# A change to a kernel

A Trainium2 kernel in Tile. Each change is traced through the code before it is run; then its result is given, and at the end why.

## The inputs

From the reference program:

~~~python
D_MODEL = 1024
BATCH = 1
SEQ = 512
DEPTH = 2
DEC_BATCH = 8
DEC_SEQ = 8
PAST_LEN = 4096
PAGE_SIZE = 128
GLA_H = 4
GLA_DK = 32
GLA_DV = 64
GLA_WIDTH = GLA_H * GLA_DV
GLA_GATE_RANK = 16
GLA_GATE_TEMP = 16.0
GLA_CHUNK = 16
RET_H = 4
RET_DK = 64
RET_DV = 64
RET_WIDTH = RET_H * RET_DV
RET_CHUNK = 64
ROPE_BASE = 10000.0
SSD_H = 8
SSD_P = 64
SSD_WIDTH = SSD_H * SSD_P
SSD_G = 2
SSD_N = 64
SSD_CONV_W = 4
SSD_CONV_DIM = SSD_WIDTH + 2 * SSD_G * SSD_N
SSD_CHUNK = 64
D_MIX = GLA_WIDTH + RET_WIDTH + SSD_WIDTH
MOE_GROUPS = 4
MOE_PER_GROUP = 4
MOE_EXPERTS = MOE_GROUPS * MOE_PER_GROUP
MOE_TOPK = 2
MOE_FF = 256
ALPHA = (2 * DEPTH) ** 0.25
BETA = (8 * DEPTH) ** -0.25
EPS = 1e-5
IN_WIDTHS = (GLA_H * GLA_DK, GLA_H * GLA_DK, GLA_WIDTH, GLA_GATE_RANK, GLA_WIDTH,
             RET_H * RET_DK, RET_H * RET_DK, RET_WIDTH, RET_WIDTH,
             SSD_WIDTH, SSD_CONV_DIM, SSD_H)
N_IN = sum(IN_WIDTHS)
kernel_name = 'hymba_gla_ret_ssd_hmoe_step'
~~~

The reference program's inputs, by name, type and shape:

~~~text
x_prompt: float32 [1, 512, 1024]
x_sample: float32 [8, 8, 1024]
c_prompt: float32 [1, 1024]
c_sample: float32 [8, 1024]
state_gla: float32 [2, 8, 4, 32, 64]
state_ret: float32 [2, 8, 4, 64, 64]
state_ssd: float32 [2, 8, 8, 64, 64]
state_conv: float32 [2, 8, 3, 768]
w_ada: float32 [2, 1024, 6144]
b_ada: float32 [2, 6144]
w_in: float32 [2, 1024, 3096]
gla_w_gate: float32 [2, 16, 128]
gla_b_gate: float32 [2, 128]
gla_norm: float32 [2, 256]
ret_norm: float32 [2, 256]
ssd_conv_w: float32 [2, 4, 768]
ssd_conv_b: float32 [2, 768]
ssd_dt_bias: float32 [2, 8]
ssd_a_log: float32 [2, 8]
ssd_d: float32 [2, 8]
ssd_norm: float32 [2, 512]
w_out: float32 [2, 1024, 1024]
ln1_g: float32 [2, 1024]
ln1_b: float32 [2, 1024]
moe_w_group: float32 [2, 1024, 4]
moe_b_group: float32 [2, 4]
moe_w_expert: float32 [2, 1024, 16]
moe_b_expert: float32 [2, 16]
moe_w1: float32 [2, 16, 1024, 256]
moe_w3: float32 [2, 16, 1024, 256]
moe_w2: float32 [2, 16, 256, 1024]
ln2_g: float32 [2, 1024]
ln2_b: float32 [2, 1024]
~~~

## The kernel

This version passes the check below. Parts that the changes do not touch are left out, as marked.

~~~python
import math
from contextlib import ExitStack, nullcontext
import numpy as np
import concourse.bass as bass
import concourse.tile as tile
from concourse import mybir
F32 = mybir.dt.float32
F32R = mybir.dt.float32r
I32 = mybir.dt.int32
AF = mybir.ActivationFunctionType
ALU = mybir.AluOpType
AX = mybir.AxisListType
PSUM = bass.MemoryType.PSUM
DRAM = bass.MemoryType.DRAM
L = 2
D = 1024
# ... lines 17 to 19 left out
T = 576
NT = 5
NB = 8
ALPHA = (2 * L) ** 0.25
EPS = 1e-5
NE = 16
NX = 4
NBLK = 3 * NE + NX
# ... lines 28 to 32 left out
def _tables():
# ... lines 34 to 47 left out
    for half in (64, 32, 16, 8):
# ... lines 49 to 51 left out
        lev.append(np.where(right, (j > ref) & (j <= i), (j > i) & (j <= ref)))
# ... lines 53 to 83 left out
    offs, n = {}, 0
    for k, v in cols.items():
        offs[k] = (n, v.shape[1])
        n += v.shape[1]
    const = np.concatenate(list(cols.values()), 1)
    half = 32
    inv = (10000.0 ** (-np.arange(half) / half)).astype(np.float32)
    pos = np.zeros((5, 128), np.float32)
    step = np.zeros((5, 128))
    for t in range(4):
        pos[t] = np.arange(128) + 128 * t
        step[t] = np.arange(128)
    pos[4, :64] = 4096 + np.arange(64) % 8
    step[4, :64] = np.arange(64) % 8
    ang = (pos[:, :, None] * inv[None, None, :]).astype(np.float32).astype(np.float64)
    sc = np.zeros((5, 128, 8))
    for h in range(4):
        sc[:, :, h] = gam[h] ** (step + 1)
        sc[:, :, 4 + h] = gam[h] ** (-(step + 1)) * 0.125
    cs = np.cos(ang)[:, :, None, :] * sc[:, :, :, None]
    sn = np.sin(ang)[:, :, None, :] * sc[:, :, :, None]
    rope = np.stack([cs, sn], 0).transpose(2, 0, 1, 3, 4).astype(np.float32)
    return const, offs, np.ascontiguousarray(rope)
_CONST, _OFFS, _ROPE = _tables()
def build(nc, tc, a, dbg=None):
    with ExitStack() as ctx:
        _body(nc, tc, a, ctx, dbg)
def _body(nc, tc, a, ctx, dbg):
    pe, dve, act, pool, sp = nc.tensor, nc.vector, nc.scalar, nc.gpsimd, nc.sync
    def mkpool(stack, name, bufs=1, **kw):
        if kw.get("space") is None:
            kw["reuse_waits"] = "tile"
        return stack.enter_context(tc.tile_pool(name=name, bufs=bufs, **kw))
    cpool = mkpool(ctx, "const")
    psp = mkpool(ctx, "ps", 5, space=PSUM)
    psx = mkpool(ctx, "psx", 2, space=PSUM)
    pap = mkpool(ctx, "pa", 1, space=PSUM)
    wraw = mkpool(ctx, "wraw", 3)
    wsp = mkpool(ctx, "wsp", 2)
    lp = mkpool(ctx, "lay", 1)
    dp = mkpool(ctx, "dram", 1, space=DRAM)
    turns, held = [0], []
    def ps(cols=512, pl=None):
        if pl is None:
            turns[0] += 1
            pl = psx if turns[0] % 7 > 4 and not held else psp
        return pl.tile([128, cols], F32, name="ps", tag="ps")
    def dump(name, ap):
        if dbg is not None and name in dbg:
            sp.dma_start(a["dbg_" + name], ap)
    nres = _OFFS["iota384"][0]
    cst = cpool.tile([128, nres], F32, name="cst")
    sp.dma_start(cst, a["consts"][:, 0:nres])
    def C(name, shape=None):
        o, n = _OFFS[name]
        v = cst[:, o:o + n]
        if shape:
            v = v.rearrange(shape[0], **shape[1])
        return v
    ident, U, SL, ones = C("ident"), C("U"), C("SL"), C("ones")
    hbuf = dp.tile([T, D], F32, name="hbuf")
    ybuf = dp.tile([1024 + T, D], F32, name="ybuf")
    xdr = dp.tile([T, D], F32, name="xdr")
    mrow = [dp.tile([256, 512], F32, name=f"mrow{l}") for l in range(L)]
    sc_ = cpool.tile([128, KD, 32], F32, name="scond")
    with ExitStack() as st:
        cp = mkpool(st, "cond")
        cT = cp.tile([128, KD, 9], F32, name="cT")
        sp.dma_start(cT, a["cT"])
        ch = cp.tile([128, KD, 9], F32, name="ch")
        pool.memset(sc_, 0.0)
        dve.tensor_scalar(ch, cT, 0.5, None, op0=ALU.mult)
        act.activation(cT, ch, AF.Tanh)
        dve.scalar_tensor_tensor(sc_[:, :, 0:9], cT, 1.0, ch, op0=ALU.add, op1=ALU.mult)
    modT = {}
    feat = {}
    mod = {}
    def ada_group(l, g):
        for _ in ada_steps(l, g):
            pass
    def ada_steps(l, g):
        c0, turn = ((0, 0), (2048, 2), (4096, 0))[g]
        acc = pap.tile([128, 512], F32, name="ada", tag="ada")
        brow = lp.tile([128, 512], F32, name="brow", tag="brow", bufs=1)
        for q in range(4):
            o = c0 + 512 * ((q + turn) % 4)
            src = a["b_ada"][l:l + 1, o:o + 512]
            sp.dma_start(brow[32 * q:32 * q + 32], bass.AP(tensor=src.tensor, offset=src.offset, ap=[[0, 32], [1, 512]]))
        for k in range(KD):
            w = wraw.tile([128, 2048], F32, name="wada", tag="raw")
            sp.dma_start(w, a["w_ada"][l, 128 * k:128 * (k + 1), c0:c0 + 2048])
            for q in range(4):
                o = 512 * ((q + turn) % 4)
                pe.matmul(acc[32 * q:32 * q + 32, :], sc_[:, k, :], w[:, o:o + 512], start=(k == 0), stop=(k == KD - 1))
            yield
        s = lp.tile([128, 512], F32, name="adas", tag="adas", bufs=2)
        dve.tensor_tensor(s, acc, brow, op=ALU.add)
        mod[l, g] = s
        if g > 0:
            sp.dma_start(mrow[l][64 * g - 64:64 * g], s[64:128])
        if g == 2:
            lnq = wraw.tile([128, 2048], F32, name="lnq", tag="raw")[0:64, 0:1024].rearrange("p (i n) -> p i n", i=2)
            for i in range(2):
                for q in range(2):
                    src = a["ln"][l, i:i + 1, 512 * q:512 * (q + 1)]
                    sp.dma_start(lnq[32 * q:32 * q + 32, i], bass.AP(tensor=src.tensor, offset=src.offset, ap=[[0, 32], [1, 512]]))
            for i in range(2):
                dve.scalar_tensor_tensor(lnq[:, i], s[0:64], 1.0, lnq[:, i], op0=ALU.add, op1=ALU.mult)
            dve.tensor_tensor(lnq[:, 1], lnq[:, 1], mod[l, 1][0:64], op=ALU.add)
            for i in range(2):
                sp.dma_start(mrow[l][128 + 64 * i:192 + 64 * i], lnq[:, i])
            ab = lp.tile([128, 2, KD], F32, name="ab", tag="ab", bufs=1)
            p = ps()
            for i in range(2):
                for j in range(4):
                    c = 64 * (4 * i + j)
                    pe.transpose(p[:, c:c + 64], lnq[:, i, 128 * j:128 * (j + 1)], ident[0:64, 0:64])
            dve.tensor_copy(ab.rearrange("p i (q j) -> p i j q", j=4), p.rearrange("p (i j q r) -> p i j q r", i=2, j=4, q=2)[..., 0])
            feat[l] = ab
        if g == 0:
            m = lp.tile([128, KD, 2, 9], F32, name="modT", tag="modT", bufs=2)
            modT[l] = m
            p = ps()
            for j in range(4):
                pe.transpose(p[:, 128 * j:128 * (j + 1)], s[:, 128 * j:128 * (j + 1)], ident)
            pv = p.rearrange("p (j q b) -> p q j b", j=4, q=4)
            mv = m.rearrange("p (q j) s b -> p s q j b", j=4)
            for h in range(2):
                act.activation(mv[:, 0, h], pv[:, h, :, 0:9], AF.Copy)
                dve.tensor_scalar(mv[:, 1, h], pv[:, 2 + h, :, 0:9], 1.0, None, op0=ALU.add)
    def load_mod_rows(dst, l, i, r, at=None):
        m = mrow[l]
        at = r if at is None else at
        for h in range(2):
# ... lines 218 to 220 left out
            sp.dma_start(dst[:64 if r else 128, at, 512 * h:512 * (h + 1)],
                         bass.AP(tensor=src.tensor, offset=src.offset, ap=[[rs, 8], [0, 8], [1, 512]] if r else [[0, 128], [1, 512]]))
    def load_row(dst, src):
        sp.dma_start(dst, bass.AP(tensor=src.tensor, offset=src.offset, ap=[[0, 128], [1, src.shape[-1]]]))
# ... lines 225 to 238 left out
    def rsqrt(dst, src, tp, n, scale=1.0):
# ... lines 240 to 245 left out
        yi = y.bitcast(I32)
        dve.tensor_scalar(yi, v.bitcast(I32), 1, None, op0=ALU.logical_shift_right)
# ... lines 248 to 252 left out
    def rsqrt1(dst, src, tp, scale=1.0):
# ... lines 254 to 256 left out
        yi = y.bitcast(I32)
        dve.tensor_scalar(yi, v.bitcast(I32), 1, None, op0=ALU.logical_shift_right)
# ... lines 259 to 262 left out
    def bc(ap, axis, n):
        return ap.unsqueeze(axis).to_broadcast(list(ap.shape[:axis]) + [n] + list(ap.shape[axis:]))
    def tsl(t):
        return slice(128 * t, min(128 * (t + 1), T))
# ... lines 267 to 291 left out
    class Stream:
# ... lines 293 to 295 left out
        def ahead(self):
            if not self.next:
                return
            if self.after and len(self.next) > 8:
                after, self.after = self.after, None
                with tc.issue_after(after.ins):
# ... lines 302 to 314 left out
            self.ready.append(w)
# ... lines 316 to 366 left out
    def decays(l, S, hT, mp, z):
# ... lines 368 to 370 left out
        gadt = zp_.tile([40, T], F32, name="gadt")
# ... lines 372 to 377 left out
        rows = mp.tile([128, 24], F32, name="rows")
        load_row(rows, a["ssd_rows"][l:l + 1, :])
# ... lines 380 to 398 left out
        with ExitStack() as st:
            tp = mkpool(st, "gat", side="right")
# ... lines 401 to 423 left out
            act.activation(rows[:, 8:16], rows[:, 8:16], AF.Exp)
            dve.tensor_scalar(rows[:, 8:16], rows[:, 8:16], -1.0, None, op0=ALU.mult)
            dve.tensor_tensor(las, dt, bc(rows[:, 8:16], 1, NT), op=ALU.mult)
# ... lines 427 to 429 left out
        return la, lac, dt, las, rows
    def conv(l, S, hT, sp_):
        sc = ExitStack()
        cp_ = mkpool(sc, "conv", side="right")
        cv = sp_.tile([128, 5, T], F32, name="cv")
        bz = sp_.tile([128, 2, T], F32, name="bz")
# ... lines 436 to 442 left out
        for pc in range(3):
            wh, wl = S.take()
            for m in range(2):
# ... lines 446 to 459 left out
                acc = cp_.tile([128, T], F32, name="cacc", tag="cacc", bufs=2)
                av = acc[:, NP:T].rearrange("p (b t) -> p b t", b=8)
# ... lines 462 to 466 left out
                tt = cp_.tile([128, T], F32, name="ctanh", tag="ctanh", bufs=1)
# ... lines 468 to 478 left out
    def ssd(l, sp_, mp, norms, cv, bz, rows, dt, las, gates):
# ... lines 480 to 505 left out
        S = sp_.tile([128, 4, 64], F32, name="S")
# ... lines 507 to 510 left out
        for t in ORDER:
# ... lines 512 to 522 left out
            dve.tensor_tensor(y[:n], pxv[:n], bc(rows[:n, 16:24], 2, 64), op=ALU.mult)
# ... lines 524 to 551 left out
            if t > 0:
# ... lines 553 to 555 left out
                else:
                    cm = sp_.tile([128, 2, 8, 64], F32, name="cm")
                    pool.memset(cm, 0.0)
                    for g in range(2):
                        r = slice(64 * g, 64 * g + 64)
                        base = cm[r, g].rearrange("p b i -> p (b i)")[:, 0:1]
                        diag = bass.AP(tensor=base.tensor, offset=base.offset, ap=[list(base.ap[0]), [72, 8], [1, 8]])
# ... lines 563 to 624 left out
        norms.append(norm)
    def gla_in(S, hT, gp):
        q = gp.tile([128, T], F32, name="q")
        k = gp.tile([128, T], F32, name="k")
# ... lines 629 to 641 left out
    def gla(l, gp, q, k, v, la, lac, gates):
        sub = ExitStack()
        qx = gp.tile([128, 4, T], F32, name="qx")
# ... lines 645 to 780 left out
        diag = bass.AP(tensor=base.tensor, offset=base.offset, ap=[list(qm.ap[0]), [72, 8], [1, 8]])
# ... lines 782 to 815 left out
        dve.tensor_reduce(ms, sqt.rearrange("p t (h d) -> p (t h) d", h=4), axis=AX.X, op=ALU.add)
# ... lines 817 to 831 left out
    def ret(l, rp, qk, v, gates):
        def norm(t, n, o):
            ov = o[:n].rearrange("p (h d) -> p h d", h=4)
            st = rp.tile([128, 4, 6], F32, name="rst", tag="rst", bufs=2)
            mv = rp.tile([128, 4, 2], F32, name="rmv", tag="rmv", bufs=2)
            rs = rp.tile([128, 4], F32, name="rrs", tag="rrs", bufs=2)
            for h in range(4):
                dve.bn_stats(st[:n, h], ov[:, h])
                dve.bn_aggr(mv[:n, h], st[:n, h])
# ... lines 841 to 844 left out
        S = rp.tile([128, 2, 128], F32, name="S")
# ... lines 846 to 848 left out
        for i, t in enumerate(ORDER):
# ... lines 850 to 905 left out
            for hp in range(2):
                qm = rp.tile([128, 2, 8, 64], F32, name="qm", tag="qm", bufs=1)
                pool.memset(qm, 0.0)
                for h2 in range(2):
                    rr = slice(64 * h2, 64 * h2 + 64)
                    base = qm[rr, h2].rearrange("p b i -> p (b i)")[:, 0:1]
                    diag = bass.AP(tensor=base.tensor, offset=base.offset, ap=[list(base.ap[0]), [72, 8], [1, 8]])
# ... lines 913 to 942 left out
    def choose(t, lg, tp, R):
# ... lines 944 to 950 left out
        def first_max(tmp, x, m, iota):
            dve.scalar_tensor_tensor(tmp, x, m, iota[:n], op0=ALU.is_ge, op1=ALU.mult)
            dve.tensor_reduce(mm, tmp, axis=AX.X, op=ALU.max)
        dve.tensor_reduce(gm, gl, axis=AX.X, op=ALU.max)
# ... lines 955 to 957 left out
        dve.tensor_reduce(m1, em, axis=AX.X, op=ALU.max)
# ... lines 959 to 961 left out
        dve.tensor_reduce(m2, em, axis=AX.X, op=ALU.max)
# ... lines 963 to 1001 left out
    def counts(tp, R, tabs):
# ... lines 1003 to 1009 left out
        dve.tensor_copy(tabs[3][:, NX:NX + 3], b)
# ... lines 1011 to 1017 left out
    def left_over(R, raw, tabs):
# ... lines 1019 to 1023 left out
            return v.rearrange("p (a b) -> p a b", a=shape[0]) if len(shape) == 2 else v
        iota = tl(256)
        sp.dma_start(iota, a["consts"][:, nres + 128:nres + 384])
        p = psx.tile([128, 64], F32, name="ps", tag="ps")
        r, A = tl(NT, 2), tl(4, 16).rearrange("p (i a) e -> p i a e", i=2)
        S = [tl(256) for _ in range(2)]
        for t in ORDER:
            n = tp_(t)
            for i in range(2):
                dve.tensor_scalar(r[:n, t, i:i + 1], R["rk"][:n, t, i:i + 1], -256.0, None, op0=ALU.add)
                dve.tensor_scalar(S[i][:n], iota[:n], r[:n, t, i:i + 1], None, op0=ALU.is_equal)
            numbers(R, t, A[:n])
            place(A, S, range(2), t, p, t == ORDER[0], t == ORDER[-1])
        pc = psx.tile([128, 64], F32, name="ps", tag="ps")[:, 0:16]
        for u in ORDER:
            n = tp_(u)
            for i in range(2):
                pe.matmul(pc, ones[:n], R["oh"][:n, u, i], start=(u == ORDER[0] and i == 0), stop=(u == ORDER[-1] and i == 1))
        has = tl(2, 16)
        for b in range(2):
            dve.tensor_scalar(has[:, b], pc, 384.0 + 128 * b, None, op0=ALU.is_gt)
        xa, xb = tl(48), tl(48)
        dve.memset(xa[:, 0:16], 0.0)
        dve.memset(xb[:, 0:16], 0.0)
        dve.tensor_copy(xa[:, 16:48], has.rearrange("p b e -> p (b e)"))
        src, dst = xa, xb
        for d in (1, 2, 4, 8, 16):
            dve.tensor_tensor(dst[:, 16:48], src[:, 16:48], src[:, 16 - d:48 - d], op=ALU.add)
            src, dst = dst, src
        num = src[:, 16:48].rearrange("p (b e) -> p b e", b=2)
        pv = p.rearrange("p (b a e) -> p b a e", b=2, a=2)
        sel, jk, ds, es = tl(2, 16), tl(2, 16), tl(NX), tl(NX)[0:1]
        for j in range(NX):
            dve.scalar_tensor_tensor(sel, num, j + 1.0, has, op0=ALU.is_equal, op1=ALU.mult)
            dve.scalar_tensor_tensor(jk, pv[:, :, 0], 1.0, sel, op0=ALU.mult, op1=ALU.mult, accum_out=ds[:, j:j + 1])
            dve.scalar_tensor_tensor(jk, pv[:, :, 1], 1.0, sel, op0=ALU.mult, op1=ALU.mult, accum_out=tabs[2][:, 3 * NE + j:3 * NE + j + 1])
            dve.scalar_tensor_tensor(jk[0:1], sel[0:1], 1.0, bc(C("iota16")[0:1], 1, 2), op0=ALU.mult, op1=ALU.mult, accum_out=es[:, j:j + 1])
        c = slice(3 * NE, 3 * NE + NX)
        dve.tensor_scalar(tabs[1][:, c], ds, 4095.0, None, op0=ALU.add)
        dve.tensor_scalar(tabs[0][:, c], tabs[1][:, c], 1023, None, op0=ALU.bitwise_and)
        dve.tensor_scalar(es, es, -1.0, 16.0, op0=ALU.mult, op1=ALU.add)
        dve.tensor_scalar(tabs[3][:, 0:NX], es, NE - 1.0, None, op0=ALU.min)
    def expert_piece(l, e, i, w):
        nm = ("moe_w1", "moe_w3", "moe_w2")[i]
        src = a[nm][l, e] if isinstance(e, int) else a[nm][l, bass.ds(e, 1)].rearrange("o a b -> (o a) b")
        nk = 2 if i == 2 else KD
        sp.dma_start(w.rearrange("p (k n) -> p k n", k=nk), src.rearrange("(p k) n -> p k n", p=128))
    def expert_w(l, e, out):
        for i, w in enumerate(out):
            expert_piece(l, e, i, w)
        return list(out)
    class Ahead:
        def __init__(self, l):
            self.l, self.raw, self.z = l, [], []
        def load(self):
            self.raw = [load_w(a["w_in"][self.l, :, c:c + 256], 256) for c in (C_SZ, C_SZ + 256)]
        def split(self):
            self.z.append(split(self.raw.pop(0)))
    class Block:
        def __init__(self, col, tabs, scat, X, x, hid, ys, sl, hi, pl):
            self.col, self.tabs, self.scat, self.hi, self.pl = col, tabs, scat, hi, pl
            self.X, (self.xh, self.xl), (self.hh, self.hl), self.ys, (self.sl, self.slp) = X, x, hid, ys, sl
        def gather(self):
            self.got = pool.indirect_dma_start(out=self.X, out_offset=None, in_=hbuf[:, :],
                                    in_offset=bass.IndirectOffsetOnAxis(ap=self.tabs[0][:, self.col:self.col + 1], axis=0),
                                    bounds_check=T - 1, oob_is_err=False)
        def split(self, i):
            self.w[i] = split(self.w[i], dst=self.hi())
        def turn(self):
            for h in range(2):
                p = ps(pl=self.pl)
                for k in range(4):
                    c = 512 * h + 128 * k
                    pe.transpose(p[:, 128 * k:128 * (k + 1)], self.X[:, c:c + 128], ident)
                pv = p.rearrange("p (k n) -> p k n", k=4)
                r = slice(4 * h, 4 * h + 4)
                act.activation(self.xh[:, r], pv, AF.Copy)
                dve.tensor_tensor(self.xl[:, r], pv, self.xh[:, r].bitcast(F32), op=ALU.subtract)
        def up(self, i):
            vh, vl = [w.rearrange("p (k n) -> p k n", k=KD) for w in self.w[i]]
            p = ps(256, self.pl)
            for k in range(KD):
                pe.matmul(p, self.xh[:, k], vh[:, k], start=(k == 0), stop=False)
                pe.matmul(p, self.xh[:, k], vl[:, k], start=False, stop=False)
                pe.matmul(p, self.xl[:, k], vh[:, k], start=False, stop=(k == KD - 1))
            if i == 0:
                act.activation(self.sl, p, AF.Silu)
            else:
                dve.tensor_tensor(self.slp.rearrange("p f a -> p a f"), self.sl.rearrange("p (a f) -> p a f", f=2),
                                  p.rearrange("p (a f) -> p a f", f=2), op=ALU.mult)
        def hid(self):
            p = ps(256, self.pl)
            for f in range(2):
                pe.transpose(p[:, 128 * f:128 * (f + 1)], self.slp[:, f], ident)
            pv = p.rearrange("p (f n) -> p f n", f=2)
            act.activation(self.hh, pv, AF.Copy)
            dve.tensor_tensor(self.hl, pv, self.hh.bitcast(F32), op=ALU.subtract)
        def down(self):
            b, hh, hl, ys = self.col, self.hh, self.hl, self.ys
            _, dsti, wt, _ = self.tabs
            vh, vl = [w.rearrange("p (f n) -> p f n", f=2) for w in self.w[2]]
            for h in range(2):
                c = slice(512 * h, 512 * (h + 1))
                p = ps(pl=self.pl)
                for f in range(2):
                    pe.matmul(p, hh[:, f], vh[:, f, c], start=(f == 0), stop=False)
                    pe.matmul(p, hh[:, f], vl[:, f, c], start=False, stop=False)
                    pe.matmul(p, hl[:, f], vh[:, f, c], start=False, stop=(f == 1))
                if h == 0:
                    act.activation(ys[:, c], p, AF.Copy, scale=wt[:, b:b + 1])
                else:
# ... lines 1135 to 1144 stand in the diff
            for _ in range(n):
                next(fill, None)
        for _ in fill:
            pass
    def chain(*gens):
        for g in gens:
            yield from g
    def phase_a(l, S, hT, gates, sL, z):
        ada, norms = ada_steps(0, 1) if l == 0 else iter(()), []
        with ExitStack() as st:
            mp = mkpool(st, "mix", side="right")
            la, lac, dt, las, rows = decays(l, S, hT, mp, z)
            gq = mkpool(st, "gq", side="right")
            (q, k, v), steps = gla_in(S, hT, gq)
            with ExitStack() as st2:
                sp_ = mkpool(st2, "ssd", side="right")
                cv, bz = conv(l, S, hT, sp_)
                sp_ = mkpool(st2, "ssdt", side="right")
                fill = chain(steps, tok_piece(S, hT, to_gate(gates[0])), ada)
                next(fill)
                next(fill)
                weave(ssd(l, sp_, mp, norms, cv, bz, rows, dt, las, gates), fill)
            (rqk, rv), steps = ret_in(S, hT, mkpool(sL, "retin"))
            with ExitStack() as st2:
                gp = mkpool(st2, "gla", side="right")
                fill = chain(steps, tok_piece(S, hT, to_gate(gates[1])))
                mixer = gla(l, gp, q, k, v, la, lac, gates)
                next(fill)
                next(mixer)
                next(fill)
                norms.pop()()
                weave(mixer, fill)
        return rqk, rv
    def phase_b(l, gates, nrm, gst, rqk, rv, x, R, tabs, rst, fill):
        if l == 0:
            sp.dma_start(x[0:64, 4, :], a["xs"])
            sp.dma_start(x[:, 0:4, :], a["xp"].rearrange("(t p) d -> p t d", p=128))
        else:
            sp.dma_start(x[0:64, 4, :], xdr[NP:T])
            for t in range(4):
                sp.dma_start(x[:, t, :], xdr[tsl(t)])
        rp = mkpool(rst, "rows1")
        g1 = rp.tile([128, 2, D], F32, name="g1")
        load_mod_rows(g1, l, 0, 0)
        load_mod_rows(g1, l, 0, 1)
        wr = rp.tile([128, KD, 20], F32, name="wr")
        sp.dma_start(wr, a["wr"][l, 0])
        br = rp.tile([128, 20], F32, name="br")
        load_row(br, a["br"][l:l + 1, :])
        tp = mkpool(rst, "tB")
        R["O"], R["Os"], R["A"] = rp.tile([128, NT, 16], F32, name="O"), rp.tile([128, 16], F32, name="Os"), rp.tile([128, NT, 2, 2, 16], F32, name="A")
        R["iota"] = rp.tile([128, 384], F32, name="iota")
        sp.dma_start(R["iota"], a["consts"][:, nres:nres + 384])
        wm = rp.tile([128, KD, 2, 20], F32, name="wm")
        sp.dma_start(wm[:, :, 0], a["wr"][l, 1])
        wsum = rp.tile([128, 2, 20], F32, name="wsum")
        mp = mkpool(gst, "mT", side="right")
# ... lines 1202 to 1239 left out
        rows = {}
        sums = rp.tile([128, NT, 2], F32, name="sums")
        def load_rows(r):
            for i in (2, 3):
                w = rp.tile([128, D], F32, name=f"r{i}", tag=f"r{i}", bufs=1)
                load_mod_rows(w.unsqueeze(1), l, i, r, 0)
                rows[r, i] = w
# ... lines 1247 to 1249 left out
        def stat(t):
# ... lines 1251 to 1256 left out
            if t != ORDER[-1]:
                dve.tensor_scalar(mu, sums[:n, t, 0:1], sums[:n, t, 1:2], -1.0 / D, op0=ALU.add, op1=ALU.mult)
                act.activation(hps[t][:n].rearrange("p k n -> p (k n)"), x[:n, t], AF.Square, bias=mu, accum_out=var)
                rsqrt1(rstd, var, tp, 1.0 / D)
            else:
                st = tp.tile([128, 2, 6], F32, name="bnst")
                mv = tp.tile([128, 2], F32, name="bnmv")
                for h in range(2):
                    dve.bn_stats(st[:n, h, :], x[:n, t, 512 * h:512 * (h + 1)])
                dve.bn_aggr(mv[:n], st[:n].rearrange("p a b -> p (a b)"))
# ... lines 1267 to 1270 left out
        def experts_in(t):
# ... lines 1272 to 1275 left out
            ra, rb = [rows[r, i][:n].rearrange("q (p k) -> q p k", k=KD) for i in (2, 3)]
# ... lines 1277 to 1320 left out
        def ranked(t):
            i = ORDER.index(t)
            A, S = R["A"][:tp_(t), t], hots[2 * i:2 * i + 2]
# ... lines 1324 to 1330 left out
            counts(tp, R, tabs)
# ... lines 1332 to 1336 left out
        def taken(blocks):
            j = slice(blocks[0], blocks[-1] + 1)
            pv = pt[:, 0:96].rearrange("p (j a e) -> p j a e", j=3, a=2)
            srci, dsti = [i[:, 0:3 * NE].rearrange("p (j e) -> p j e", j=3)[:, j] for i in tabs[0:2]]
            dve.tensor_scalar(dsti, pv[:, j, 0], 4095.0, None, op0=ALU.add)
            last.append(dve.tensor_scalar(srci, dsti, 1023, None, op0=ALU.bitwise_and))
        heads = ret(l, rtp, rqk, rv, gates)
        done = set()
        def advance(k, until=None):
            while k > 0 or (until is not None and until not in done):
                u = next(heads, NT)
                if u is not None:
                    done.add(u)
                if NT in done:
# ... lines 1351 to 1354 left out
        for i, t in enumerate(ORDER):
# ... lines 1356 to 1361 left out
            for _ in range(3):
# ... lines 1363 to 1374 left out
        held.append(pt)
        turned = out_turn(ORDER[0], (0, 1))
        for i, t in enumerate(ORDER):
# ... lines 1378 to 1382 left out
            for _ in range(2):
# ... lines 1384 to 1405 left out
        act.activation(tabs[2][:, 0:3 * NE].rearrange("p (j e) -> p j e", j=3),
# ... lines 1407 to 1411 left out
    def experts(last, l, x, R, tabs, rows2, rqk, rv, ahead):
        rk = rqk.rearrange("p t h s d -> p (t h s d)")
        Xs = [rk[:, 0:D], rk[:, D:2 * D], rv.rearrange("p t d -> p (t d)")[:, 0:D]]
        sl = rk[:, 2 * D:2 * D + 256], rk[:, 2 * D + 256:2 * D + 512].rearrange("p (f a) -> p f a", f=2)
        def two():
            return rows2.tile([128, 2, D], F32, name="rows", tag="rows", bufs=1)
        ln1 = two()
        tail = []
        scat = []
        with ExitStack() as sE:
# ... lines 1422 to 1424 left out
            Xs.append(ep.tile([128, D], F32, name="X3"))
# ... lines 1426 to 1430 left out
            hids.append([h3[:, 0], h3[:, 1]])
            sl2 = rv.rearrange("p t d -> p (t d)")[:, D:D + 256], lp.tile([128, 2, 128], F32, name="slp2", tag="gtanh", bufs=2)
            yss = [ep.tile([128, D], F32, name=f"ys{i}") for i in range(2)]
# ... lines 1434 to 1444 left out
            def aside(b):
                if 2 <= b < 2 + NT:
                    n, xt = tp_(b - 2), x[:tp_(b - 2), b - 2]
                    with tc.issue_after(bl[b + 1].got.ins):
# ... lines 1449 to 1456 left out
                if b == NE - 2:
# ... lines 1458 to 1460 left out
                    tail.append(g2)
            bl = [Block(b, tabs, scat, Xs[b % 2], xs[b % 2], hids[b % 2], yss[b % 2], sl, hi, psp) for b in range(NE)]
            b2 = [Block(NE + b, tabs, scat, Xs[2 + b % 2], xs[b % 2], hids[2], yss[1 - b % 2], sl2, None, psx) for b in range(NE)]
            b3 = [Block(2 * NE + b, tabs, scat, Xs[2 + b % 2], xs[b % 2], hids[3], yss[b % 2], sl2, None, psx) for b in range(NE)]
# ... lines 1465 to 1473 left out
            nx, second, third = [nc.values_load(tabs[3][0:1, NX + i:NX + i + 1], min_val=0, max_val=m)
                                 for i, m in enumerate((NX, 2 ** NE - 1, 2 ** NE - 1))]
# ... lines 1476 to 1479 left out
            with tc.issue_after(last.ins):
# ... lines 1481 to 1507 left out
                    b2[b].w = b3[b].w = bl[b].w
                    with has(b):
                        b2[b].turn()
                        with has(b, third):
                            b3[b].gather()
                        b2[b].up(0)
                        b2[b].up(1)
                        b2[b].hid()
                        with has(b, third):
                            b3[b].turn()
                            b3[b].up(0)
                            b3[b].up(1)
                            b3[b].hid()
                if b + 2 < NE:
                    with has(b + 2):
                        b2[b + 2].gather()
                if b + 1 < NE:
                    bl[b + 1].turn()
                    if b + 2 < NE:
                        bl[b + 2].gather()
                    bl[b + 1].split(1)
                if b > 0:
                    bl[b - 1].down()
                    bl[b - 1].scatter()
                if b < NE:
                    bl[b].hid()
                aside(b)
            raw = rows2.tile([128, 2048], F32, name="wraw", tag="raw", bufs=1)
            his = [pair(w2p) for _ in range(2)]
            with ExitStack() as sI:
                for j in range(NX):
                    sI.enter_context(tc.If(nx > j))
                    if j == 0:
                        left_over(R, raw, tabs)
                    q = Block(3 * NE + j, tabs, scat, Xs[j % 2], xs[j % 2], hids[j % 2], yss[j % 2], sl,
                              iter([his[0], his[1], his[0]]).__next__, psx)
                    e = sp.value_load(tabs[3][0:1, j:j + 1], min_val=0, max_val=NE - 1)
                    q.w = [raw] * 3
                    q.gather()
                    for i in range(2):
                        expert_piece(l, e, i, raw)
                        q.split(i)
                    q.turn()
                    q.up(0)
                    q.up(1)
                    expert_piece(l, e, 2, raw)
                    q.split(2)
                    q.hid()
                    q.down()
                    q.scatter()
        return tail[0]
    def combine(l, x, g2, rqk, sG, then, mid=None):
        rp = mkpool(sG, "comb")
        done, chains, loads = [], [], []
        rk = rqk.rearrange("p t h s d -> p (t h s d)")
        bufs = [[rp.tile([128, D], F32, name=f"y{c}{i}") for c in "ab"] for i in range(2)] + [[rk[:, 0:D], rk[:, D:2 * D]]]
        def sums(t):
            n, r = tp_(t), int(t == 4)
            xt = x[:n, t]
            i = ORDER.index(t)
            ya, yb = bufs[i % 3]
            for y, i in ((ya, 0), (yb, 1)):
                loads.append(sp.dma_start(y[:n], ybuf[1024 * i + 128 * t:1024 * i + 128 * t + n]))
            add = (pool if done else dve).tensor_tensor(ya[:n], ya[:n], yb[:n], op=ALU.add)
            with ExitStack() as order:
                for o in [x[-1] for x in (done[-2:-1], chains[-1:] if mid is None else chains[-2:-1]) if x]:
                    order.enter_context(tc.issue_after(o.ins))
                dve.tensor_tensor(ya[:n], ya[:n], g2[:n, r], op=ALU.mult)
            st = rp.tile([128, 4], F32, name="cst", tag="cst", bufs=2)
            dve.scalar_tensor_tensor(xt, ya[:n], 1.0, xt, op0=ALU.mult, op1=ALU.add, accum_out=st[:n, 0:1])
            dve.tensor_scalar(st[:n, 1:2], st[:n, 0:1], -1.0 / D, None, op0=ALU.mult)
            act.activation(ya[:n], xt, AF.Square, bias=st[:n, 1:2], accum_out=st[:n, 2:3])
            return st, add
        def norm(t, st):
            n = tp_(t)
            xt = x[:n, t]
            rsqrt1(st[:n, 3:4], st[:n, 2:3], rp, 1.0 / D)
            if mid is None:
                chains.append(dve.tensor_scalar(st[:n, 0:1], st[:n, 1:2], st[:n, 3:4], None, op0=ALU.mult))
                act.activation(xt, xt, AF.Identity, scale=st[:n, 3:4], bias=st[:n, 0:1])
            else:
                chains.append(dve.scalar_tensor_tensor(xt, xt, st[:n, 1:2], mid[:n], op0=ALU.add, op1=ALU.mult))
                act.activation(xt, xt, AF.Copy, scale=st[:n, 3:4])
            return then(t)
        for t in ORDER:
            st, add = sums(t)
            done.append(norm(t, st))
            yield add, loads[-1]
    def feat_ab(l, tp):
        m = modT[l]
        if l == 0:
            return m[:, :, 1], m[:, :, 0]
        lnT = tp.tile([128, 2, KD], F32, name="lnT")
        sp.dma_start(lnT, a["lnT"][l - 1])
        A = tp.tile([128, KD, 9], F32, name="fA")
        B = tp.tile([128, KD, 9], F32, name="fB")
        dve.tensor_tensor(A, m[:, :, 1], bc(lnT[:, 0], 2, 9), op=ALU.mult)
        dve.tensor_tensor(B, m[:, :, 1], bc(lnT[:, 1], 2, 9), op=ALU.mult)
        dve.tensor_tensor(B, B, m[:, :, 0], op=ALU.add)
        return A, B
    def enter(l, gst, hst, ahead=None):
        gp = mkpool(gst, "gates", side="right")
        gates = [gp.tile([128, NT, 256], F32, name=f"gate{i}") for i in range(4)]
        pool.memset(gates[0][64:128, 4], 0.0)
        nrm = gp.tile([128, 8], F32, name="nrm")
        sp.dma_start(nrm, a["normT"][l])
        hh = mkpool(hst, "hh", side="right")
        hT = [hh.tile([128, KD, T], F32R, name=f"hT{i}") for i in range(2)]
        S = Stream(l, [hh.tile([128, KD * 40], F32R, name=f"w40{i}") for i in range(2)])
        if ahead:
            S.next = S.next[2:]
            zw = ahead.z
        else:
            zw = [S.take(), S.take()]
        late = []
        def tile_in(t, xt, AB, tp):
            last = make_hT(t, xt, hT, *AB, tp)
            late.append(t)
            if len(late) > 1:
                tile_z()
            return last
        def tile_z():
            t = late.pop(0)
            for h in range(2):
                tok_chunk(hT, zw[h], t, lambda p, n: to_gate(gates[2 + h])(t, p, n))
        return gates, nrm, hT, S, tile_in, tile_z
    gst, hst = ExitStack(), ExitStack()
    ada_group(0, 0)
    gates, nrm, hT, S, tile_in, tile_z = enter(0, gst, hst)
    with ExitStack() as sX:
        xp = mkpool(sX, "xA")
        x = xp.tile([128, NT, D], F32, name="x")
        sp.dma_start(x[0:64, 4, :], a["xs"])
        for t in range(4):
            sp.dma_start(x[:, t, :], a["xp"][tsl(t)])
        AB = feat_ab(0, xp)
        for t in ORDER:
            tile_in(t, x[:tp_(t), t], AB, xp)
    for l in range(L):
        with ExitStack() as sL:
            rqk, rv = phase_a(l, S, hT, gates, sL, tile_z)
            hst.close()
            xp = mkpool(sL, "xB")
            x = xp.tile([128, NT, D], F32, name="x")
            rt = lp.tile([128, 256], F32, name="route", tag="gtanh", bufs=2)
            R = dict(oh=rt[:, 0:160].rearrange("p (t i e) -> p t i e", t=NT, i=2), w=rt[:, 160:170].rearrange("p (t i) -> p t i", t=NT),
                     rk=rt[:, 170:180].rearrange("p (t i) -> p t i", t=NT))
            tabs = [xp.tile([128, NBLK], I32, name="srci"), xp.tile([128, NBLK], I32, name="dsti"),
                    xp.tile([128, NBLK], F32, name="wslot"), xp.tile([1, NX + 3], I32, name="ebi")]
            with ExitStack() as rst:
                fill = chain(ada_steps(l, 2), *[ada_steps(l + 1, g) for g in range(2) if l + 1 < L])
                last = phase_b(l, gates, nrm, gst, rqk, rv, x, R, tabs, rst, fill)
                gst.close()
            for _ in fill:
                pass
            ahead = Ahead(l + 1) if l + 1 < L else None
            rows2 = mkpool(sL, "rows2")
            g2 = experts(last, l, x, R, tabs, rows2, rqk, rv, ahead)
            def norm_rows():
                ln2 = rows2.tile([128, 2, D], F32, name="ln2", tag="raw", bufs=1)
                for i in range(2):
                    load_row(ln2[:, i], a["ln"][l, 2 + i:3 + i, :])
                return ln2
            with ExitStack() as sG:
                if l + 1 < L:
                    gst, hst = ExitStack(), ExitStack()
                    gates, nrm, hT, S, tile_in, tile_z = enter(l + 1, gst, hst, ahead)
                    fp = mkpool(sG, "fab")
                    AB = feat_ab(l + 1, fp)
                    def then(t):
                        n = tp_(t)
                        return tile_in(t, x[:n, t], AB, fp)
                    for i, (add, load) in enumerate(combine(l, x, g2, rqk, sG, then)):
                        if i == 2:
                            S.after = load
                    with tc.issue_after(load.ins):
                        ln2 = norm_rows()
                    for t in ORDER:
                        n = tp_(t)
                        with tc.issue_after(add.ins):
                            pool.tensor_tensor(x[:n, t], x[:n, t], ln2[:n, 0], op=ALU.mult)
                            pool.tensor_tensor(x[:n, t], x[:n, t], ln2[:n, 1], op=ALU.add)
                        sp.dma_start(xdr[128 * t:128 * t + n], x[:n, t])
                else:
                    ln2 = norm_rows()
                    def then(t):
                        n = tp_(t)
                        o = pool.tensor_tensor(x[:n, t], x[:n, t], ln2[:n, 1], op=ALU.add)
                        sp.dma_start(a["yp"][tsl(t)] if t < 4 else a["ys"], x[:n, t])
                        return o
                    for _ in combine(l, x, g2, rqk, sG, then, ln2[:, 0]):
                        pass
_H = [("xp", (NP, D)), ("xs", (NS, D)), ("cT", (128, KD, 9)), ("consts", _CONST.shape), ("rope", _ROPE.shape),
      ("w_ada", (L, D, 6 * D)), ("b_ada", (L, 6 * D)), ("w_in", (L, D, 3096)), ("gate_w", (L, 17, 128)),
      ("ssd_rows", (L, 24)), ("normT", (L, 128, 8)), ("conv_w", (L, 128, 6, 5)), ("st_conv", (L, 128, 6, 8, 3)),
      ("st_gla", (L, 128, 8, 64)), ("st_ret", (L, 128, 2, 8, 64)), ("st_ssd", (L, 128, 8, 256)),
      ("w_out", (L, D, D)), ("ln", (L, 4, D)), ("lnT", (L, 128, 2, KD)), ("wr", (L, 2, 128, KD, 20)), ("br", (L, 20)),
      ("moe_w1", (L, NE, D, 256)), ("moe_w3", (L, NE, D, 256)), ("moe_w2", (L, NE, 256, D))]
_O = [("yp", (NP, D)), ("ys", (NS, D)), ("gla_p", (L, 128, 64)), ("ret_p", (L, 128, 2, 64)), ("ssd_p", (L, 128, 4, 64)),
      ("conv_p", (L, 128, 6, 3)), ("gla_s", (L, 128, 8, 64)), ("ret_s", (L, 128, 2, 8, 64)), ("ssd_s", (L, 128, 8, 256)),
      ("conv_s", (L, 128, 6, 24))]
def _lay(i):
    c = np.concatenate
    i = {k: np.asarray(v) for k, v in i.items()}
    o = {}
    o["xp"] = i["x_prompt"].reshape(NP, D)
    o["xs"] = i["x_sample"].reshape(NS, D)
    o["cT"] = c([i["c_prompt"], i["c_sample"]], 0).T.reshape(KD, 128, 9).transpose(1, 0, 2)
    o["consts"] = _CONST
    o["rope"] = _ROPE
    o["gate_w"] = c([i["gla_w_gate"], i["gla_b_gate"][:, None]], 1)
    o["ssd_rows"] = c([i["ssd_dt_bias"], i["ssd_a_log"], i["ssd_d"]], 1)
    o["normT"] = c([i["gla_norm"], i["ret_norm"], i["ssd_norm"]], 1).reshape(L, 8, 128).transpose(0, 2, 1)
    o["conv_w"] = c([i["ssd_conv_w"], i["ssd_conv_b"][:, None]], 1).reshape(L, 5, 6, 128).transpose(0, 3, 2, 1)
    o["st_conv"] = i["state_conv"].reshape(L, NB, 3, 6, 128).transpose(0, 4, 3, 1, 2)
    o["st_gla"] = i["state_gla"].transpose(0, 2, 3, 1, 4).reshape(L, 128, NB, 64)
    o["st_ret"] = i["state_ret"].reshape(L, NB, 2, 2, 64, 64).transpose(0, 3, 4, 2, 1, 5).reshape(L, 128, 2, NB, 64)
    o["st_ssd"] = i["state_ssd"].reshape(L, NB, 2, 4, 64, 64).transpose(0, 2, 4, 1, 3, 5).reshape(L, 128, NB, 256)
    o["ln"] = np.stack([i["ln1_g"], i["ln1_b"], i["ln2_g"], i["ln2_b"]], 1)
    o["lnT"] = o["ln"][:, 2:4].reshape(L, 2, KD, 128).transpose(0, 3, 1, 2)
    wr = c([i["moe_w_group"], i["moe_w_expert"]], 2)
    o["wr"] = np.stack([wr.reshape(L, 128, KD, 20), wr.reshape(L, KD, 128, 20).transpose(0, 2, 1, 3)], 1)
    o["br"] = c([i["moe_b_group"], i["moe_b_expert"]], 1)
    for k in ("w_ada", "b_ada", "w_in", "w_out", "moe_w1", "moe_w3", "moe_w2"):
        o[k] = i[k]
    return {k: np.ascontiguousarray(o[k]) for k, _ in _H}
def _unlay(r):
    gp = r["gla_p"].reshape(L, 1, 4, 32, 64)
    rp = r["ret_p"].reshape(L, 2, 64, 2, 64).transpose(0, 3, 1, 2, 4).reshape(L, 1, 4, 64, 64)
    sp = r["ssd_p"].reshape(L, 2, 64, 4, 64).transpose(0, 1, 3, 2, 4).reshape(L, 1, 8, 64, 64)
    cp = r["conv_p"].transpose(0, 3, 2, 1).reshape(L, 1, 3, 768)
    gs = r["gla_s"].reshape(L, 4, 32, NB, 64).transpose(0, 3, 1, 2, 4)
    rs = r["ret_s"].reshape(L, 2, 64, 2, NB, 64).transpose(0, 4, 3, 1, 2, 5).reshape(L, NB, 4, 64, 64)
    ss = r["ssd_s"].reshape(L, 2, 64, NB, 4, 64).transpose(0, 3, 1, 4, 2, 5).reshape(L, NB, 8, 64, 64)
    cs = r["conv_s"].reshape(L, 128, 6, NB, 3).transpose(0, 3, 4, 2, 1).reshape(L, NB, 3, 768)
    out = (r["yp"].reshape(1, NP, D), r["ys"].reshape(NB, 8, D), gp, rp, sp, cp, gs, rs, ss, cs)
    return tuple(np.ascontiguousarray(x) for x in out)
def kernel(**inputs):
    import concourse.bacc as _bacc
    from concourse.bass_utils import run_bass_kernel_spmd as _run
    nc = _bacc.Bacc("TRN2", target_bir_lowering=False, num_devices=1)
    arrays = _lay(inputs)
    aps = {}
    for name, _ in _H:
# ... lines 1752 to 1759 left out
~~~

## The check

Each version is built for the chip and then run in the instruction-level simulator with its race detector on. The run must end, and the outputs must be finite and agree with the reference within bounds. A version can fail by a data race, a semaphore race, a deadlock, NaN or inf, wrong values, a read of memory that it has not written, or a refusal by the build. The simulator fills memory that was never written with NaN and refuses most reads of bytes that still belong to an earlier tile. Tile gives a tile its slot at its first write; tiles of one tag take their slots in the order in which the code first writes them, while other ready work may be reordered; a deadlock over slots is found when the kernel is built.

## Change 1, to the kernel above

~~~diff
--- before.py
+++ after.py
@@ -1135,10 +1135,8 @@
                     dve.tensor_scalar(ys[:, c], p, wt[:, b:b + 1], None, op0=ALU.mult)
         def scatter(self):
             st = pool.indirect_dma_start(out=ybuf[:, :], in_=self.ys, in_offset=None,
-                                         out_offset=bass.IndirectOffsetOnAxis(ap=self.tabs[1][:, self.col:self.col + 1], axis=0),
-                                         bounds_check=1024 + T - 1, oob_is_err=False)
-            for o in self.scat:
-                tc.declare_no_dep(st.ins, o.ins, reason="rows are distinct")
+                                         out_offset=bass.IndirectOffsetOnAxis(ap=self.tabs[0][:, self.col:self.col + 1], axis=0),
+                                         bounds_check=T - 1, oob_is_err=False, compute_op=ALU.add)
             self.scat.append(st)
     def weave(main, fill, n=1):
         for _ in main:
~~~

### Trace

1. The diff has one hunk, in `Block.scatter`.
 - `out_offset` changes from `self.tabs[1][...]` (`dsti`) to `self.tabs[0][...]` (`srci`), both I32 of `[128, NBLK]`.
 - `bounds_check` changes from `1024 + T - 1` = 1599 to `T - 1` = 575.
 - `compute_op=ALU.add` is added, so the DMA reads and rewrites `ybuf`, a DRAM tile of `[1600, 1024]` F32.
 - The loop `for o in self.scat: tc.declare_no_dep(...)` goes. `self.scat.append(st)` stays.

2. Legality of the accumulating DMA. Is the issuing engine allowed to do it? The instruction is on `pool`. The Trainium skill's DMA page ties per-element accumulate to the GpSimd path. Source `ys` and destination `ybuf` are both F32, so there is no cast. The printed lines give no ground for a refusal.

3. The new index. `dsti` is `pv + 4095.0` and `srci` is `dsti & 1023`. An empty slot has pv = 0, so 4095 in `dsti` and 1023 in `srci`. 1023 > 575, so empty slots are skipped, as 4095 > 1599 was before. A filled slot for token 300, choice 1, has `dsti` 1324 and `srci` 300. `gather` already reads the same column with the same bound 575, so `tabs[0]` is written before this use. The extra columns 48..51 are made in `left_over` by the same formula before the `Block` with col `3 * NE + j` uses them. This closes.

4. Repeated rows inside one DMA. The DMA page warns that a repeated destination loses an addend. One block holds slots of one expert, and the two choices of a token are different experts: `m1` and `m2` are taken by successive maxima, though the masking lines between them are left out. Nothing printed shows a repeat inside one block. Token 300's two choices therefore come from two different DMAs.

5. Order between DMAs. Could two accumulates on row 300 overlap and lose one? The DMA page says nothing holds the bytes between the read and the write, so a completion wait is needed. The destination is given as `ybuf[:, :]`, the whole tile, and the removed `declare_no_dep` was what dropped the edges. Tile now tracks each scatter against the earlier one and puts in the semaphore wait. The removal fits the add, and no new wait points backwards: scatter b waits for scatter b-1, which is earlier on the same `pool` queue. No race and no cycle follows from this.

6. What an accumulate reads. The first unconditional scatter of layer 0 is `bl[0].scatter()`, issued in the loop trip with b = 1. For token 300 it computes `ybuf[300] + ys`. Who wrote `ybuf[300]` before? `ybuf = dp.tile([1024 + T, D], ...)` only declares it. Among the printed lines the only write to `ybuf` is `out=ybuf[:, :]` in `scatter`; no memset and no DMA of zeros is printed, and the diff adds none. The earlier version needed none, since it overwrote each of the rows that are read. The bytes of row 300 are thus unwritten DRAM, filled with NaN. NaN + ys = NaN, and the second choice's add keeps it NaN.

7. The reader. `combine` is untouched: `sp.dma_start(y[:n], ybuf[1024 * i + 128 * t:1024 * i + 128 * t + n])` for i = 0 and 1. For t = 4, n = 64, i = 1 it reads rows 1536..1599. The highest row now reachable by a scatter is 575, so rows 1024..1599 are written by no printed line at all. `yb` is NaN on every schedule, even if the lower half had been zeroed. Then `ya + yb` goes into `x` through `dve.scalar_tensor_tensor(xt, ya[:n], 1.0, xt, ...)`, into the norm statistics, `then(t)` and the next layer, or `yp` and `ys`.

8. Could this appear as a refused read rather than NaN? `dp` is the only DRAM pool in the kernel and `ybuf` is a tile of its own in it, so its bytes belong to no earlier tile. The refusal for an earlier tile's bytes does not fit; the NaN fill does.

9. Layer 1. Even with zeroed rows, no printed line clears `ybuf` between layers, so layer 1 would add onto layer 0's sums, a wrong finite value. The NaN is met earlier.

10. Weighing: order, index and engine hold. The base of the sum is never set, and `combine` still reads the second half that nothing fills. Both are certain on every schedule and start in layer 0's experts. The forecast is NaN on the way to the outputs; a refused unwritten read is the lesser alternative, and stale layer-0 sums come last.

Verdict before the run: it produces NaN or inf (chance of passing: 2 in 100).

### Result

The version produced NaN or inf.

~~~text
NonfiniteError: ybuf_81 has 65536 nan elements, 100%
~~~

## Trying a fix

Steps 6, 7 and 9 found this: the message's 65536 is 64 × 1024, the size of either `ybuf` load in `combine` for t = 4, all NaN. A repair can zero rows 0..575 in each layer before its scatters and read only that one summed half.

~~~diff
--- before.py
+++ after.py
@@ -143,5 +143,5 @@
     ident, U, SL, ones = C("ident"), C("U"), C("SL"), C("ones")
     hbuf = dp.tile([T, D], F32, name="hbuf")
-    ybuf = dp.tile([1024 + T, D], F32, name="ybuf")
+    ybuf = dp.tile([T, D], F32, name="ybuf")
     xdr = dp.tile([T, D], F32, name="xdr")
     mrow = [dp.tile([256, 512], F32, name=f"mrow{l}") for l in range(L)]
@@ -1430,4 +1430,7 @@
             sl2 = rv.rearrange("p t d -> p (t d)")[:, D:D + 256], lp.tile([128, 2, 128], F32, name="slp2", tag="gtanh", bufs=2)
             yss = [ep.tile([128, D], F32, name=f"ys{i}") for i in range(2)]
+            pool.memset(yss[0], 0.0)
+            for t in range(NT):
+                sp.dma_start(ybuf[tsl(t)], yss[0][:tp_(t)])
             idx, hidx = [0], [0]
             pools = [wraw, wraw, wraw, wr2, wr2, rows2]
@@ -1559,17 +1562,15 @@
         done, chains, loads = [], [], []
         rk = rqk.rearrange("p t h s d -> p (t h s d)")
-        bufs = [[rp.tile([128, D], F32, name=f"y{c}{i}") for c in "ab"] for i in range(2)] + [[rk[:, 0:D], rk[:, D:2 * D]]]
+        bufs = [rp.tile([128, D], F32, name=f"ya{i}") for i in range(2)] + [rk[:, 0:D]]
         def sums(t):
             n, r = tp_(t), int(t == 4)
             xt = x[:n, t]
             i = ORDER.index(t)
-            ya, yb = bufs[i % 3]
-            for y, i in ((ya, 0), (yb, 1)):
-                loads.append(sp.dma_start(y[:n], ybuf[1024 * i + 128 * t:1024 * i + 128 * t + n]))
-            add = (pool if done else dve).tensor_tensor(ya[:n], ya[:n], yb[:n], op=ALU.add)
+            ya = bufs[i % 3]
+            loads.append(sp.dma_start(ya[:n], ybuf[tsl(t)]))
             with ExitStack() as order:
                 for o in [x[-1] for x in (done[-2:-1], chains[-1:] if mid is None else chains[-2:-1]) if x]:
                     order.enter_context(tc.issue_after(o.ins))
-                dve.tensor_tensor(ya[:n], ya[:n], g2[:n, r], op=ALU.mult)
+                add = dve.tensor_tensor(ya[:n], ya[:n], g2[:n, r], op=ALU.mult)
             st = rp.tile([128, 4], F32, name="cst", tag="cst", bufs=2)
             dve.scalar_tensor_tensor(xt, ya[:n], 1.0, xt, op0=ALU.mult, op1=ALU.add, accum_out=st[:n, 0:1])
~~~

Each `experts` call zeroes all 576 rows from `yss[0]` before any scatter, and Tile orders those writes after the previous layer's loads. `combine` then reads finite sums once. No new SBUF tile is needed. Risks: a left-out line using the old upper half, the yielded `add` now being a Vector instruction, so its `issue_after` no longer orders the Pool work, and a race or lost addend between scatters hidden so far. These weigh less than the closed fault. Chance of passing: 77 in 100.

The patched version passed the check.

The run confirms that zeroing before the scatters and one load per tile together cure the fault in the simulator; the patched version was not run on a chip. The shrunken `ybuf` was not tested alone. The cost is order: scatters wait for the zero stores, and the first write of `down` into `yss[0]` waits until they have read it. The Pool-side hold of `issue_after(add.ins)` is lost. Layer 0's zeroing could also stand beside the declaration of `ybuf`.

## Why change 1 failed

The rule comes from the code and the Trainium skill's DMA page: an accumulating DMA reads its destination, so something must set that destination before the first add, and again before each new sum in the same buffer.

In the passing kernel the scatter overwrote rows chosen by `tabs[1]`, over both halves, so no base was needed.

A chip would be harmed: the code adds to, and reads, bytes the kernel never set, whatever they hold (not run).

The trace in hindsight. Steps 6 and 7 decided it, and both hold. The result supports the NaN fill over the refused read weighed in step 8. Step 9's second fault, layer 1 adding onto layer 0, was never seen in a run; the patched version closes it by storing zeros again in each `experts` call. Step 4 rested on left-out masking lines, and step 6 on no left-out line writing `ybuf`; the all-NaN message agrees with the latter for the load it reports, but does not tell which of the two halves that load read. The failing run's message says nothing about step 5's ordering of the scatters; the patched version keeps the same accumulating scatters without the declared independence, and passes with the race detector on.

To carry over. When a scatter changes from overwrite to accumulate, find the line that sets the destination before the first add of each new sum, and check that every reader loads only rows that some line still sets.
